# A change to a kernel

A Trainium2 kernel in Tile. Each change is traced through the code before it is run; then its result is given, and at the end why.

## The inputs

From the reference program:

~~~python
D_MODEL = 1024
BATCH = 1
SEQ = 512
DEPTH = 1
LRU_WIDTH = D_MODEL // 4
LRU_BLOCKS = 4
LRU_BLOCK_W = LRU_WIDTH // LRU_BLOCKS
LRU_CONV = 4
LRU_C = 8.0
GLA_HEADS = 4
GLA_DV = (D_MODEL // 4) // GLA_HEADS
GLA_DK = GLA_DV // 2
GLA_GATE_RANK = 16
GLA_TAU = 16.0
GLA_CHUNK = 64
MOBA_HEADS = 8
MOBA_DH = (D_MODEL // 2) // MOBA_HEADS
MOBA_BLOCK = 256
MOBA_TOPK = 3
MOBA_Q_CHUNK = 128
REL_BUCKETS = 32
REL_MAX_DIST = 128
D_FF = -(-8 * D_MODEL // (3 * 256)) * 256
GLA_QK_W = GLA_HEADS * GLA_DK
GLA_V_W = GLA_HEADS * GLA_DV
MOBA_W = MOBA_HEADS * MOBA_DH
D_MIX = LRU_WIDTH + GLA_V_W + MOBA_W
IN_SPLITS = (LRU_WIDTH, LRU_WIDTH, GLA_QK_W, GLA_QK_W, GLA_V_W, GLA_GATE_RANK, GLA_V_W, MOBA_W, MOBA_W, MOBA_W)
D_IN = sum(IN_SPLITS)
RMS_EPS = 1e-6
NEG_INF = -1e30
kernel_name = "hymba_rglru_gla_moba_sandwich"
_drawn_inputs = setup_inputs
def setup_inputs(seed: int = 0) -> dict:
    key = jax.random.key(seed)
    ks = jax.random.split(key, 24)
    f32 = jnp.float32
    L = DEPTH
    def nrm(k, shape, scale):
        return jax.random.normal(k, shape, f32) * scale
    u = jax.random.uniform(ks[12], (L, LRU_WIDTH), f32, 0.9, 0.999) ** (1.0 / LRU_C)
    return {
        'x': nrm(ks[0], (BATCH, SEQ, D_MODEL), 1.0),
        'pre_mix_norm': 1.0 + nrm(ks[1], (L, D_MODEL), 0.02),
        'post_mix_norm': 1.0 + nrm(ks[2], (L, D_MODEL), 0.02),
        'pre_ffn_norm': 1.0 + nrm(ks[3], (L, D_MODEL), 0.02),
        'post_ffn_norm': 1.0 + nrm(ks[4], (L, D_MODEL), 0.02),
        'w_in': nrm(ks[5], (L, D_MODEL, D_IN), D_MODEL ** -0.5),
        'w_out': nrm(ks[6], (L, D_MIX, D_MODEL), D_MIX ** -0.5),
        'lru_conv_w': nrm(ks[7], (L, LRU_CONV, LRU_WIDTH), LRU_CONV ** -0.5),
        'lru_conv_b': nrm(ks[8], (L, LRU_WIDTH), 0.01),
        'lru_wa': nrm(ks[9], (L, LRU_BLOCKS, LRU_BLOCK_W, LRU_BLOCK_W), LRU_BLOCK_W ** -0.5),
        'lru_ba': nrm(ks[10], (L, LRU_WIDTH), 0.01),
        'lru_wx': nrm(ks[11], (L, LRU_BLOCKS, LRU_BLOCK_W, LRU_BLOCK_W), LRU_BLOCK_W ** -0.5),
        'lru_bx': nrm(ks[13], (L, LRU_WIDTH), 0.01),
        'lru_lambda': jnp.log(u) - jnp.log1p(-u),
        'gla_gate_w2': nrm(ks[14], (L, GLA_GATE_RANK, GLA_QK_W), GLA_GATE_RANK ** -0.5),
        'gla_gate_b': nrm(ks[15], (L, GLA_QK_W), 0.01),
        'gla_norm': 1.0 + nrm(ks[16], (L, GLA_V_W), 0.02),
        'rel_bias': nrm(ks[17], (REL_BUCKETS, MOBA_HEADS), 0.2),
        'w_ffn_gate': nrm(ks[18], (L, D_MODEL, D_FF), D_MODEL ** -0.5),
        'w_ffn_up': nrm(ks[19], (L, D_MODEL, D_FF), D_MODEL ** -0.5),
        'w_ffn_down': nrm(ks[20], (L, D_FF, D_MODEL), D_FF ** -0.5),
    }
def setup_inputs(seed=0):
    import zlib
    import numpy as np
    out = dict(_drawn_inputs(seed))
    spreads = {}
    factors = {'post_mix_norm': 3.405,
     'pre_ffn_norm': 3.634,
     'post_ffn_norm': 17.602,
     'lru_ba': 64.0,
     'lru_bx': 64.0,
     'gla_gate_b': 8.0,
     'gla_norm': 4.248,
     'lru_conv_b': 4.052,
     'rel_bias': 3.23}
    for name, (base, spread) in spreads.items():
        noise = np.random.default_rng([zlib.crc32(name.encode()), seed]).standard_normal(out[name].shape)
        drawn = base * np.exp(spread * noise) if base else spread * noise
        out[name] = __import__('jax').numpy.asarray(drawn.astype(out[name].dtype))
    for name, factor in factors.items():
        out[name] = (out[name] * factor).astype(out[name].dtype)
    return out
~~~

## The kernel

This version passes the check below.

~~~python
from contextlib import ExitStack
import numpy as np
import concourse.bass as bass
import concourse.tile as tile
from concourse import mybir
from concourse._compat import with_exitstack
from concourse.masks import make_identity
F32 = mybir.dt.float32
F32R = mybir.dt.float32r
AF = mybir.ActivationFunctionType
ALU = mybir.AluOpType
AX = mybir.AxisListType
PSUM = bass.MemoryType.PSUM
DRAM = bass.MemoryType.DRAM
S = 512
D = 1024
DC = D // 128
NT = S // 128
DFF = 2816
NF = DFF // 128
EPS = 1e-6
NEG = -1e30
HEADS = 8
BUCKETS = 32
REL_MAX = 128
ZW = 383
WARM = (19, 0)
LRU_D = 8.7
LRU_E = 1.6
GLA_D = 3.9
GLA_0 = 1.0
LATE_LO = True
LOADS = (1, 2, 2, 4)
START = "S0 R0 C00 C01 T01 D0 B1 R1 T00 H00 W1 L00 C11 C10 M00 H01 T11 L01 S2 T10 R2 H10 L10 H11 M01 M10 L11 M11 C20 T20 C21 W2 B3 T21 H20 R3 L20 M02 H21 M12 M20 C30 T30 H30 C31 L21 M21 M22 L30 T31 M30 H31 L31 M31 M32"
Z_D = 11.2
QK_D = 0.0
ENG = {mybir.EngineType.PE}
FINE_ATT = True
FINE_LRU = True
SM_D = 2.9
NEXT_D = 0.3
PT_D = 2.1
PT_0 = 3.2
KV_A = 4.2
KV_B = 0.0
ON_D = 1.8
GLR_D = 3.9
KET_D = 5.3
LRU_S = 2.9
LRU_0 = 4.3
QB = 1
QKB = 2
SPR_D = 0.3
def bucket_starts():
    n = np.arange(S)
    nf = np.maximum(n, 1).astype(np.float32)
    half = BUCKETS // 2
    large = half + (np.log(nf / np.float32(half)) / np.float32(np.log(REL_MAX / half))
                    * np.float32(BUCKETS - half)).astype(np.int32)
    b = np.where(n < half, n, np.minimum(large, BUCKETS - 1))
    return [int(np.searchsorted(b, i)) for i in range(BUCKETS)] + [S]
class Weave:
    def __init__(self):
        self.now = 0.0
        self.side = []
    def add(self, gen, delay=0.0):
        self.side.append([self.now + delay, gen, None])
    def run(self):
        for item in list(self.side):
            while item[0] <= self.now and (item[2] is None or item[2]()):
                item[2] = None
                step = next(item[1], None)
                if step is None:
                    self.side.remove(item)
                    break
                if callable(step):
                    item[2] = step
                    continue
                self.now += step[0]
                item[0] = self.now + step[1]
                break
    def main(self, dur, fn):
        fn()
        self.now += dur
        self.run()
    def drain(self, idle=0.3):
        while self.side:
            self.now += idle
            self.run()
@with_exitstack
def tile_hybrid_layer(ctx: ExitStack, tc: tile.TileContext,
                      x, pre_mix_norm, post_mix_norm, pre_ffn_norm, post_ffn_norm, w_in, w_out,
                      conv_w, conv_b, wa, ba, wx, bx, lam, gate_w2, gate_b, gla_norm, rel_bias,
                      w_gate, w_up, w_down, out):
    nc = tc.nc
    V = nc.vector
    pool = lambda **k: ctx.enter_context(tc.tile_pool(**k))
    const = pool(name="const", bufs=1)
    wraw = pool(name="wraw", bufs=4)
    whl = pool(name="whl", bufs=4)
    small = pool(name="small", bufs=8)
    psum = pool(name="psum", bufs=4, space=PSUM)
    dram = pool(name="dram", bufs=1, space=DRAM)
    W = Weave()
    w_in, w_out, w_gate, w_up, w_down = (w[0] for w in (w_in, w_out, w_gate, w_up, w_down))
    def bank(tag):
        return psum.tile([128, 512], F32, name=tag, tag=tag)
    def split_psum(ph, hi, lo, scale=None):
        if scale is None:
            nc.scalar.activation(hi, ph, AF.Copy)
            V.tensor_tensor(out=lo, in0=ph, in1=hi.bitcast(F32), op=ALU.subtract)
        else:
            nc.scalar.activation(hi, ph, AF.Copy, scale=scale)
            V.scalar_tensor_tensor(out=lo, in0=ph, scalar=scale, in1=hi.bitcast(F32),
                                   op0=ALU.mult, op1=ALU.subtract)
    def split_sbuf(t, hi, lo, eng=None):
        nc.scalar.activation(hi, t, AF.Copy)
        (eng or V).tensor_tensor(out=lo, in0=t, in1=hi.bitcast(F32), op=ALU.subtract)
    def col_chunk(w, c0, nch, col, width):
        return w[c0 * 128:(c0 + nch) * 128, col:col + width].rearrange("(c p) n -> p c n", p=128)
    chunks = []
    def add(key, src, late=False):
        chunks.append((key, src, late))
    def add_cols(key, w, col, width=256, cuts=(4, 4)):
        c0 = 0
        for i, n in enumerate(cuts):
            add((key, i), col_chunk(w, c0, n, col, width))
            c0 += n
    GV_CUTS = (3, 3, 2)
    MV_CUTS = (2, 2, 2, 2)
    add_cols("gv", w_in, 768, 272, GV_CUTS)
    add_cols("lru_x", w_in, 0)
    add_cols("gqk", w_in, 512)
    add_cols("mq0", w_in, 1296)
    add_cols("mk0", w_in, 1808)
    add_cols("mv", w_in, 2320, 512, MV_CUTS)
    add_cols("mq1", w_in, 1552)
    add_cols("mk1", w_in, 2064)
    add_cols("lru_g", w_in, 256)
    add_cols("g_out", w_in, 1040)
    KORD = [4, 5, 0, 1, 2, 3, 6, 7]
    for i, k in enumerate(KORD):
        add(("wo", k), w_out[k * 128:(k + 1) * 128, :], i >= 4)
    for f in range(0, NF, 2):
        add_cols(("gate", f), w_gate, f * 128)
        add_cols(("up", f), w_up, f * 128)
    for f in range(NF):
        add(("down", f), w_down[f * 128:(f + 1) * 128, :])
    where = {c[0]: i for i, c in enumerate(chunks)}
    ready = {}
    state = dict(fine=True, load=0, split=0, ahead=0)
    late = {}
    def pump_load(n):
        while state["load"] < min(n, len(chunks)):
            key, src, _ = chunks[state["load"]]
            t = wraw.tile([128, 1024], F32, name="wraw")
            if len(src.shape) == 3:
                w = src.shape[1] * src.shape[2]
                dst = t[:, :w].rearrange("p (c n) -> p c n", c=src.shape[1])
            else:
                w = src.shape[1]
                dst = t[:, :w]
            nc.sync.dma_start(dst, src)
            ready[key] = (t, w, src.shape)
            state["load"] += 1
    def pump_split(n, eng=None):
        while state["split"] < min(n, len(chunks)):
            key, src, lt = chunks[state["split"]]
            if lt and "pool" not in late:
                break
            pump_load(state["split"] + 1)
            t, w, shp = ready[key]
            p = late["pool"] if lt else whl
            hi = p.tile([128, 1024], F32R, name="whi")
            lo = p.tile([128, 1024], F32R, name="wlo")
            for c in (slice(0, w // 2), slice(w // 2, w)) if state["fine"] else (slice(0, w),):
                split_sbuf(t[:, c], hi[:, c], lo[:, c], eng)
            if len(shp) == 3:
                hi, lo = (q[:, :w].rearrange("p (c n) -> p c n", c=shp[1]) for q in (hi, lo))
            ready[key] = (hi, lo)
            state["split"] += 1
    def get(key, ahead=None):
        i = where[key]
        ahead = state["ahead"] if ahead is None else ahead
        pump_split(i + 1)
        pump_load(i + 5)
        pump_split(i + 1 + ahead)
        return ready[key]
    mixp = tc.alloc_tile_pool(name="mixp", bufs=1, side="left")
    mixH = mixp.tile([128, 8, S], F32R, name="mixH")
    mixL = mixp.tile([128, 8, S], F32R, name="mixL")
    htp = tc.alloc_tile_pool(name="htp", bufs=1, side="left")
    hH = htp.tile([128, DC, S], F32R, name="hH")
    hL = htp.tile([128, DC, S], F32R, name="hL")
    sp = tc.alloc_tile_pool(name="startp", bufs=2, side="right")
    def rstd_of(ss, n, width):
        v = small.tile([128, 16], F32, name="rs")
        V.tensor_scalar(out=v[:, :n], in0=ss, scalar1=1.0 / width, scalar2=EPS, op0=ALU.mult, op1=ALU.add)
        o = small.tile([128, 16], F32, name="rstd")
        nc.gpsimd.tensor_tensor(out=o[:, :n], in0=v[:, :n], in1=mhalf[:, :n], op=ALU.pow)
        return o
    def square(t, pl, cs=slice(0, D)):
        junk = pl.tile([128, D], F32, name="nh")
        ss = small.tile([128, 1], F32, name="ss")
        nc.scalar.activation(junk[:, cs], xt[t][:, cs], AF.Square, accum_out=ss)
        return ss
    def transpose_half(t, h, dst_hi, dst_lo, half):
        p = bank("at")
        for c in range(4):
            cc = half * 4 + c
            nc.tensor.transpose(p[:, c * 128:(c + 1) * 128], h[:, cc * 128:(cc + 1) * 128], ident)
        pv = p.rearrange("p (c n) -> p c n", c=4)
        sl = (slice(None), slice(half * 4, half * 4 + 4), slice(t * 128, (t + 1) * 128))
        split_psum(pv, dst_hi[sl], dst_lo[sl])
    def post_norm(pl, po, xtile, g, dst=None):
        ss = small.tile([128, 2], F32, name="ss2")
        rs = small.tile([128, 2], F32, name="rs2")
        y = []
        for half in range(2):
            cs = slice(half * 512, (half + 1) * 512)
            junk = pl.tile([128, 512], F32, name="pj")
            nc.scalar.activation(junk, po[half], AF.Square, accum_out=ss[:, half:half + 1])
            if half == 0:
                V.tensor_scalar(out=ss[:, 0:1], in0=ss[:, 0:1], scalar1=EPS * D, scalar2=None, op0=ALU.add)
            else:
                V.tensor_scalar(out=rs[:, 0:1], in0=ss[:, 1:2], scalar1=ss[:, 0:1], scalar2=1.0 / D,
                                op0=ALU.add, op1=ALU.mult)
                nc.gpsimd.tensor_tensor(out=rs[:, 1:2], in0=rs[:, 0:1], in1=mhalf[:, :1], op=ALU.pow)
            yy = pl.tile([128, 512], F32, name="py")
            V.tensor_tensor(out=yy, in0=po[half], in1=g[:, cs], op=ALU.mult)
            y.append(yy)
        for half in range(2):
            cs = slice(half * 512, (half + 1) * 512)
            V.scalar_tensor_tensor(out=xtile[:, cs], in0=y[half], scalar=rs[:, 1:2], in1=xtile[:, cs],
                                   op0=ALU.mult, op1=ALU.add)
            if dst is not None:
                nc.sync.dma_start(dst[:, cs], xtile[:, cs])
    def mm3(ps, lh, ll, rh, rl, start, stop):
        nc.tensor.matmul(ps, lhsT=lh, rhs=rh, start=start, stop=False)
        nc.tensor.matmul(ps, lhsT=lh, rhs=rl, start=False, stop=False)
        nc.tensor.matmul(ps, lhsT=ll, rhs=rh, start=False, stop=stop)
    def unit_fm(ps, key, rh, rl, i, j, c, tok=slice(0, S)):
        hi, lo = get((key, i))
        cs = slice(j * 128, (j + 1) * 128)
        cc = 4 * i + c
        mm3(ps[j][:, tok], hi[:, c, cs], lo[:, c, cs], rh[:, cc, tok], rl[:, cc, tok], cc == 0, cc == DC - 1)
    def part_fm(ps, key, rh, rl, i, tok=slice(0, S), js=(0, 1)):
        for j in js:
            for c in range(4):
                W.main(0.645 * (tok.stop - tok.start) / S, lambda: unit_fm(ps, key, rh, rl, i, j, c, tok))
    def proj_fm(key):
        ps = [bank("mm") for _ in range(2)]
        for i in range(2):
            part_fm(ps, key, hH, hL, i)
        return ps
    def part_tm(o, key, width, cuts, t, i, late_lo=False):
        ts = slice(t * 128, (t + 1) * 128)
        c0 = sum(cuts[:i])
        def one(c, k):
            hi, lo = get((key, i))
            cc = c0 + c
            lhs, rhs = ((hH, hi), (hH, lo), (hL, hi))[k]
            nc.tensor.matmul(o, lhsT=lhs[:, cc, ts], rhs=rhs[:, c, :], start=cc == 0 and k == 0,
                             stop=cc == DC - 1 and k == 2)
        if late_lo:
            for k in range(3):
                for c in range(cuts[i]):
                    W.main(0.215 * width / S, lambda: one(c, k))
        else:
            for c in range(cuts[i]):
                def unit():
                    for k in range(3):
                        one(c, k)
                W.main(0.645 * width / S, unit)
    def proj_tm(key, width, cuts):
        ps = [bank("mm") for _ in range(NT)]
        for i in range(len(cuts)):
            for t in range(NT):
                part_tm(ps[t][:, :width], key, width, cuts, t, i)
        return ps
    HALVES = (slice(0, S // 2), slice(S // 2, S))
    xt = [sp.tile([128, D], F32, name=f"x{t}", bufs=1) for t in range(NT)]
    gsb = sp.tile([128, D], F32, name="gsb", bufs=1)
    for t, n in enumerate(LOADS):
        nc.sync.dma_start(xt[t], x[0, t * 128:(t + 1) * 128])
        if t == 0:
            nc.sync.dma_start(gsb, pre_mix_norm.broadcast_to([128, D]))
        pump_load(n)
    ident = const.tile([128, 128], F32)
    make_identity(nc, ident)
    mhalf = const.tile([128, 16], F32)
    nc.gpsimd.memset(mhalf, -0.5)
    NV = 19
    vcol = const.tile([128, NV], F32)
    vecs = {}
    def vec(name, j):
        c = vecs[name] + j
        return vcol[:, c:c + 1]
    pe_order = ctx.enter_context(tc.manual_schedule(engines=ENG))
    with tc.manual_schedule():
        wm = bank("mm")
        for i in range(WARM[0]):
            nc.tensor.transpose(wm[:, :128], ident, ident)
        for i in range(WARM[1]):
            nc.tensor.transpose(wm[:, :128], ident, ident)
        h = [sp.tile([128, D], F32, name=f"h{t}", bufs=1) for t in range(NT)]
        sums, rstd, tp, gv = {}, {}, {}, [bank("mm") for _ in range(NT)]
        def sq_act(t):
            sums[t] = square(t, sp)
        def sq_dve(t):
            junk = sp.tile([128, D], F32, name="nh")
            sums[t] = small.tile([128, 1], F32, name="ss")
            V.tensor_tensor_reduce(out=junk, in0=xt[t], in1=xt[t], op0=ALU.mult, op1=ALU.add,
                                   scale=1.0, scalar=0.0, accum_out=sums[t])
        def sq_both(t):
            a = square(t, sp, slice(0, D // 2))
            junk = sp.tile([128, D], F32, name="nh")
            b = small.tile([128, 1], F32, name="ss")
            cs = slice(D // 2, D)
            V.tensor_tensor_reduce(out=junk[:, cs], in0=xt[t][:, cs], in1=xt[t][:, cs], op0=ALU.mult, op1=ALU.add,
                                   scale=1.0, scalar=EPS * D, accum_out=b)
            sums[t] = (a, b)
        def rs(t):
            if isinstance(sums[t], tuple):
                a, b = sums[t]
                v = small.tile([128, 1], F32, name="ss")
                V.tensor_scalar(out=v, in0=a, scalar1=b, scalar2=1.0 / D, op0=ALU.add, op1=ALU.mult)
                rstd[t] = small.tile([128, 16], F32, name="rstd")
                nc.gpsimd.tensor_tensor(out=rstd[t][:, :1], in0=v, in1=mhalf[:, :1], op=ALU.pow)
            else:
                rstd[t] = rstd_of(sums[t], 1, D)
        def scale(t, half):
            cs = slice(half * 512, (half + 1) * 512)
            V.scalar_tensor_tensor(out=h[t][:, cs], in0=xt[t][:, cs], scalar=rstd[t][:, 0:1], in1=gsb[:, cs],
                                   op0=ALU.mult, op1=ALU.mult)
        def flip(t, half):
            p = tp[t, half] = bank("at")
            for c in range(4):
                cc = half * 4 + c
                nc.tensor.transpose(p[:, c * 128:(c + 1) * 128], h[t][:, cc * 128:(cc + 1) * 128], ident)
        def part(t, half):
            sl = (slice(None), slice(half * 4, half * 4 + 4), slice(t * 128, (t + 1) * 128))
            return tp[t, half].rearrange("p (c n) -> p c n", c=4), hH[sl], hL[sl]
        def hi(t, half):
            p, a, b = part(t, half)
            nc.scalar.activation(a, p, AF.Copy)
        def lo(t, half):
            p, a, b = part(t, half)
            V.tensor_tensor(out=b, in0=p, in1=a.bitcast(F32), op=ALU.subtract)
        def wsplit(i, eng):
            pump_split(i + 1, eng)
        def mm(t, i):
            part_tm(gv[t][:, :272], "gv", 272, GV_CUTS, t, i, LATE_LO)
        ops = dict(B=sq_both, S=sq_act, Q=sq_dve, R=rs, C=scale, T=flip, H=hi, L=lo, M=mm,
                   W=lambda i: wsplit(i, nc.gpsimd), D=lambda i: wsplit(i, V))
        for step in START.split():
            ops[step[0]](*(int(c) for c in step[1:]))
        state["ahead"] = 2
        state["fine"] = FINE_LRU
    sp.release()
    qkp = tc.alloc_tile_pool(name="qkp", bufs=1, side="right")
    vrow = const.tile([NV, 128], F32)
    r = 0
    for name, src, n in (("conv_w", conv_w, 8), ("conv_b", conv_b, 2), ("ba", ba, 2), ("bx", bx, 2),
                         ("lam", lam, 2), ("gate_b", gate_b, 1), ("gla_norm", gla_norm, 2)):
        if name == "conv_w":
            src = src[0].rearrange("w (a b) -> (w a) b", b=128)
        else:
            src = src.rearrange("o (a b) -> (o a) b", b=128)
        nc.sync.dma_start(vrow[r:r + n, :], src)
        vecs[name] = r
        r += n
    bdw = {}
    for nm, w in (("wa", wa), ("wx", wx)):
        t = htp.tile([128, 2, 128], F32, name=f"bd_{nm}")
        V.memset(t, 0.0)
        for half in range(2):
            nc.sync.dma_start(t[half * 64:(half + 1) * 64, :, half * 64:(half + 1) * 64],
                                w[0].rearrange("(j e) i o -> e i j o", e=2)[half])
        bdw[nm] = t
    gw2 = htp.tile([16, 128], F32, name="gw2")
    nc.sync.dma_start(gw2, gate_w2[0])
    pv = bank("at")
    nc.tensor.transpose(pv[:, :NV], vrow, ident[:NV, :NV])
    V.tensor_copy(vcol, pv[:, :NV])
    gp = tc.alloc_tile_pool(name="gp", bufs=1, side="right")
    def tg(shape=(128, S)):
        t = gp.tile([128, S + 3], F32, name="g", tag="g", bufs=12)
        if len(shape) == 3:
            return t[:, :shape[1] * shape[2]].rearrange("p (a b) -> p a b", a=shape[1])
        return t[:shape[0], :shape[1]]
    lamv = vcol[:, vecs["lam"]:vecs["lam"] + 2]
    sc = htp.tile([128, 16], F32, name="sc")
    e, z, z2, acc, m, w8, w4 = (sc[:, 2 * i:2 * i + 2] for i in range(7))
    lru_h = []
    vtok = gp.tile([128, NT, 256], F32, name="vtok")
    glr = gp.tile([128, NT, 16], F32, name="glr")
    rmask = htp.tile([128, 8, 64], F32, name="rmask")
    amask = htp.tile([128, 128], F32, name="amask")
    def softplus_lam():
        V.tensor_scalar(out=z, in0=lamv, scalar1=-1.0, scalar2=None, op0=ALU.mult)
        V.tensor_scalar(out=m, in0=z, scalar1=0.0, scalar2=None, op0=ALU.max)
        V.tensor_tensor(out=z, in0=lamv, in1=z, op=ALU.max)
        nc.scalar.activation(e, z, AF.Exp, scale=-1.0)
        V.tensor_scalar(out=z, in0=e, scalar1=2.0, scalar2=None, op0=ALU.add)
        V.reciprocal(z, z)
        V.tensor_tensor(out=z, in0=z, in1=e, op=ALU.mult)
        V.tensor_tensor(out=z2, in0=z, in1=z, op=ALU.mult)
        V.tensor_scalar(out=acc, in0=z2, scalar1=1.0 / 15, scalar2=1.0 / 13, op0=ALU.mult, op1=ALU.add)
        for d in (11, 9, 7, 5, 3, 1):
            V.tensor_tensor(out=acc, in0=acc, in1=z2, op=ALU.mult)
            V.tensor_scalar(out=acc, in0=acc, scalar1=1.0 / d, scalar2=None, op0=ALU.add)
        V.tensor_tensor(out=acc, in0=acc, in1=z, op=ALU.mult)
        V.scalar_tensor_tensor(out=m, in0=acc, scalar=2.0, in1=m, op0=ALU.mult, op1=ALU.add)
        V.tensor_scalar(out=w8, in0=m, scalar1=-8.0, scalar2=None, op0=ALU.mult)
        V.tensor_scalar(out=w4, in0=m, scalar1=4.0, scalar2=None, op0=ALU.mult)
    def lru_gen(ps):
        xcs, rs, us, las, lts = [], [], [], [], []
        for j in range(2):
            xp = tg((128, S + 3))
            V.memset(xp[:, 0:3], 0.0)
            nc.scalar.activation(xp[:, 3:], ps[j], AF.Copy)
            xc = tg()
            V.tensor_scalar(out=xc, in0=xp[:, 0:S], scalar1=vec("conv_w", j), scalar2=vec("conv_b", j),
                            op0=ALU.mult, op1=ALU.add)
            for w in range(1, 4):
                V.scalar_tensor_tensor(out=xc, in0=xp[:, w:w + S], scalar=vec("conv_w", 2 * w + j), in1=xc,
                                       op0=ALU.mult, op1=ALU.add)
            xcs.append(xc)
        softplus_lam()
        yield 0.0, LRU_D
        for j in range(2):
            pr, pi = bank("at"), bank("at")
            nc.tensor.matmul(pr, lhsT=bdw["wa"][:, j, :], rhs=xcs[j], start=True, stop=True)
            nc.tensor.matmul(pi, lhsT=bdw["wx"][:, j, :], rhs=xcs[j], start=True, stop=True)
            rr, u = tg(), tg()
            nc.scalar.activation(rr, pr, AF.Sigmoid, bias=vec("ba", j))
            nc.scalar.activation(u, pi, AF.Sigmoid, bias=vec("bx", j))
            V.tensor_tensor(out=u, in0=u, in1=xcs[j], op=ALU.mult)
            rs.append(rr)
            us.append(u)
            yield 1.71, LRU_S
        yield 0.0, LRU_E
        for j in range(2):
            a, tt = tg(), tg()
            nc.scalar.activation(a, rs[j], AF.Exp, scale=w8[:, j:j + 1])
            nc.scalar.activation(tt, rs[j], AF.Tanh, scale=w4[:, j:j + 1])
            las.append(a)
            lts.append(tt)
        for j in range(2):
            nc.scalar.activation(lts[j], lts[j], AF.Sqrt)
        for j in range(2):
            mult = tg()
            V.scalar_tensor_tensor(out=mult, in0=las[j], scalar=1.0, in1=lts[j], op0=ALU.add, op1=ALU.mult)
            V.memset(mult[:, 0:1], 1.0)
            V.tensor_tensor(out=us[j], in0=us[j], in1=mult, op=ALU.mult)
            hh = mixp.tile([128, S], F32, name=f"lruh{j}")
            V.tensor_tensor_scan(out=hh, data0=las[j], data1=us[j], initial=0.0, op0=ALU.mult, op1=ALU.add)
            lru_h.append(hh)
    got = {}
    ygla = []
    def gla_gen():
        pgl = bank("at")
        for t in range(NT):
            nc.tensor.transpose(pgl[:16, t * 128:(t + 1) * 128], glr[:, t, :], ident)
        glrT = tg((16, S))
        V.tensor_copy(glrT, pgl[:16, :])
        yield 0.43, GLR_D
        pz = bank("at")
        nc.tensor.matmul(pz, lhsT=gw2, rhs=glrT, start=True, stop=True)
        ga, gm, cum, e1 = tg(), tg(), tg(), tg()
        nc.scalar.activation(ga, pz, AF.Abs, bias=vec("gate_b", 0))
        V.tensor_scalar(out=gm, in0=pz, scalar1=vec("gate_b", 0), scalar2=0.0, op0=ALU.add, op1=ALU.min)
        nc.scalar.activation(ga, ga, AF.Exp, scale=-1.0)
        nc.scalar.activation(ga, ga, AF.Ln, bias=1.0)
        V.tensor_tensor(out=gm, in0=gm, in1=ga, op=ALU.subtract)
        V.tensor_tensor_scan(out=cum, data0=rmask.rearrange("p a b -> p (a b)"), data1=gm, initial=0.0,
                             op0=ALU.mult, op1=ALU.add)
        e2, e3 = tg(), tg()
        nc.scalar.activation(e1, cum, AF.Exp, scale=1.0 / 16)
        nc.scalar.activation(e2, cum, AF.Exp, scale=-1.0 / 16)
        cum3 = cum.rearrange("p (a b) -> p a b", b=64)
        V.tensor_tensor(out=e3.rearrange("p (a b) -> p a b", b=64),
                        in0=cum3[:, :, 63:64].to_broadcast([128, 8, 64]), in1=cum3, op=ALU.subtract)
        nc.scalar.activation(e3, e3, AF.Exp, scale=1.0 / 16)
        yield 0.86, Z_D
        yield lambda: "gqk" in got
        ps = got["gqk"]
        qd, kd, ke = tg(), tg(), tg()
        V.tensor_tensor(out=ke, in0=ps[1], in1=e3, op=ALU.mult)
        V.scalar_tensor_tensor(out=qd, in0=ps[0], scalar=32.0 ** -0.5, in1=e1, op0=ALU.mult, op1=ALU.mult)
        V.tensor_tensor(out=kd, in0=ps[1], in1=e2, op=ALU.mult)
        qdz = gp.tile([128, NT, 4, 128], F32, name="qdz")
        nc.gpsimd.memset(qdz, 0.0)
        for h in range(4):
            hs = slice(32 * h, 32 * h + 32)
            nc.scalar.activation(qdz[hs, :, h, :], qd[hs].rearrange("p (t n) -> p t n", t=NT), AF.Copy)
        yield 0.0, GLA_D
        pk = bank("at")
        for t in range(NT):
            nc.tensor.transpose(pk[:, t * 128:(t + 1) * 128], ke[:, t * 128:(t + 1) * 128], ident)
        ket = tg((128, NT, 128))
        nc.scalar.activation(ket.rearrange("p a b -> p (a b)"), pk, AF.Copy)
        stt = gp.tile([128, 8, 256], F32, name="stt")
        nc.gpsimd.memset(stt[:, 1:, :], 0.0)
        yield 0.43, KET_D
        def kv(c):
            t, cc = divmod(c, 2)
            pkv = bank("at")
            cs = slice(64 * cc, 64 * cc + 64)
            nc.tensor.matmul(pkv[:, :256], lhsT=ket[cs, t, :], rhs=vtok[cs, t, :], start=True, stop=True)
            for h in range(4):
                hs, vs = slice(32 * h, 32 * h + 32), slice(64 * h, 64 * h + 64)
                if c == 0:
                    V.tensor_copy(stt[hs, 1, vs], pkv[hs, vs])
                else:
                    V.scalar_tensor_tensor(out=stt[hs, c + 1, vs], in0=stt[hs, c, vs],
                                           scalar=e1[hs, 64 * c + 63:64 * c + 64], in1=pkv[hs, vs],
                                           op0=ALU.mult, op1=ALU.add)
        on = gp.tile([128, NT, 256], F32, name="on")
        for t in range(NT):
            pa = bank("at")
            ts = slice(t * 128, (t + 1) * 128)
            nc.tensor.matmul(pa, lhsT=kd[:, ts], rhs=qdz[:, t].rearrange("p a b -> p (a b)"),
                             start=True, stop=True)
            at = tg((128, 4, 128))
            V.tensor_tensor(out=at, in0=pa.rearrange("p (a b) -> p a b", a=4),
                            in1=amask[:, None, :].to_broadcast([128, 4, 128]), op=ALU.mult)
            kv(2 * t)
            yield 1.3, KV_A
            if 2 * t + 1 < 7:
                kv(2 * t + 1)
            po = bank("at")
            for h in range(4):
                vs = slice(64 * h, 64 * h + 64)
                nc.tensor.matmul(po[:, vs], lhsT=at[:, h, :], rhs=vtok[:, t, vs], start=h == 0, stop=False,
                                 skip_group_check=True)
            for cc in range(2):
                c = 2 * t + cc
                if c:
                    cs = slice(64 * cc, 64 * cc + 64)
                    nc.tensor.matmul(po[cs, :256], lhsT=qd[:, 64 * c:64 * c + 64], rhs=stt[:, c, :],
                                     start=False, stop=True, skip_group_check=True)
            sq = gp.tile([128, 256], F32, name="sq", bufs=2)
            nc.scalar.activation(sq, po[:, :256], AF.Square)
            ss = small.tile([128, 4], F32, name="ss4")
            V.tensor_reduce(out=ss, in_=sq.rearrange("p (a b) -> p a b", a=4), axis=AX.X, op=ALU.add)
            rstd = rstd_of(ss, 4, 64)
            V.tensor_tensor(out=on[:, t].rearrange("p (a b) -> p a b", a=4),
                            in0=po[:, :256].rearrange("p (a b) -> p a b", a=4),
                            in1=rstd[:, :4, None].to_broadcast([128, 4, 64]), op=ALU.mult)
            yield 2.2, KV_B
        yield 0.0, ON_D
        for j in range(2):
            p = bank("at")
            for t in range(NT):
                nc.tensor.transpose(p[:, t * 128:(t + 1) * 128], on[:, t, j * 128:(j + 1) * 128], ident)
            y = mixp.tile([128, S], F32, name=f"ygla{j}")
            nc.scalar.activation(y, p, AF.Copy, scale=vec("gla_norm", j))
            ygla.append(y)
            yield 0.43, 0.2
    nc.gpsimd.memset(rmask, 1.0)
    nc.gpsimd.memset(rmask[:, :, 0:1], 0.0)
    nc.gpsimd.memset(amask, 1.0)
    nc.gpsimd.affine_select(out=amask, in_=amask, pattern=[[1, 128]], compare_op=ALU.is_ge, fill=0.0,
                            base=0, channel_multiplier=-1)
    nc.gpsimd.memset(amask[0:64, 64:128], 0.0)
    starts = bucket_starts()
    relT = htp.tile([HEADS, BUCKETS], F32, name="relT")
    nc.sync.dma_start(relT, rel_bias.rearrange("b h -> h b"))
    rel31 = htp.tile([128, HEADS], F32, name="rel31")
    nc.sync.dma_start(rel31, rel_bias[BUCKETS - 1:BUCKETS, :].broadcast_to([128, HEADS]))
    for t in (relT, rel31):
        nc.gpsimd.tensor_scalar(out=t, in0=t, scalar1=-1.0, scalar2=None, op0=ALU.mult)
    brev = htp.tile([HEADS, ZW], F32, name="brev")
    nc.gpsimd.memset(brev[:, 256:ZW], -NEG)
    for b in range(BUCKETS):
        lo, hi = starts[b], min(starts[b + 1], 256)
        if hi > lo:
            nc.gpsimd.tensor_copy(brev[:, 256 - hi:256 - lo],
                                  relT[:, b:b + 1].to_broadcast([HEADS, hi - lo]))
    bscr = dram.tile([HEADS, 128, ZW], F32, name="bscr")
    nc.gpsimd.dma_start(bscr, brev[:, None, :].to_broadcast([HEADS, 128, ZW]))
    def spread(dst, e, row, src):
        es = slice(64 * e, 64 * e + 64)
        nc.sync.dma_start(dst[64 * row:64 * row + 64, e, :].bitcast(F32), src[es].bitcast(F32))
    def spread_gen(dst, hi, lo):
        for e in range(2):
            spread(dst, e, e, hi)
            spread(dst, e, 1 - e, lo)
        yield 0.0, 0.0
    def evac_q(ps):
        o = []
        for j in range(2):
            hi = qkp.tile([128, S], F32R, name="qh", bufs=QB)
            lo = qkp.tile([128, S], F32R, name="ql", bufs=QB)
            split_psum(ps[j], hi, lo, -0.125)
            qs = qkp.tile([128, 2, S], F32R, name="qs", bufs=QKB)
            W.add(spread_gen(qs, hi, lo), SPR_D)
            o.append(qs)
        return o
    def evac_k(ps):
        o = []
        for j in range(2):
            hi = qkp.tile([128, S], F32R, name="kh", bufs=QB)
            lo = qkp.tile([128, S], F32R, name="kl", bufs=QKB)
            split_psum(ps[j], hi, lo)
            ks = qkp.tile([128, 2, S], F32R, name="ks", bufs=QKB)
            W.add(spread_gen(ks, hi, hi), SPR_D)
            o.append((ks, lo))
        return o
    for t in range(NT):
        V.tensor_copy(glr[:, t, :], gv[t][:, 256:272])
        nc.scalar.activation(vtok[:, t, :], gv[t][:, :256], AF.Copy)
    W.add(gla_gen(), GLA_0)
    W.add(lru_gen(proj_fm("lru_x")), LRU_0)
    W.run()
    got["gqk"] = proj_fm("gqk")
    qk = {}
    q0 = evac_q(proj_fm("mq0"))
    qk[0] = list(zip(q0, evac_k(proj_fm("mk0"))))
    psv = proj_tm("mv", 512, MV_CUTS)
    assert len(ygla) == 2, W.now
    W.drain()
    gp.release()
    ap = tc.alloc_tile_pool(name="ap", bufs=1, side="right")
    v2 = ap.tile([128, NT, HEADS, 128], F32R, name="v2")
    for t in range(NT):
        split_psum(psv[t].rearrange("p (h d) -> p h d", h=HEADS), v2[:, t, :, 0:64], v2[:, t, :, 64:128])
    trev = {}
    def load_trev(h):
        t = ap.tile([128, S], F32, name="trev", bufs=2)
        nc.gpsimd.tensor_copy(t[:, 0:256], rel31[:, h:h + 1].to_broadcast([128, 256]))
        nc.gpsimd.dma_start(t[:, 256:512], bass.AP(tensor=bscr.tensor, offset=bscr.offset + h * 128 * ZW + 127,
                                                   ap=[[ZW - 1, 128], [1, 256]]))
        trev[h] = t
    cur = {}
    done = set()
    def att_gen(h):
        g, j, e = h // 4, (h // 2) % 2, h % 2
        yield lambda: g in qk
        qs, (ks, kl) = qk[g][j]
        es = slice(64 * e, 64 * e + 64)
        if h not in trev:
            load_trev(h)
        if h + 1 < HEADS:
            load_trev(h + 1)
        T = trev.pop(h)
        P = []
        rsum = small.tile([128, 4], F32, name="rsum")
        rr = small.tile([128, 4], F32, name="rr")
        for t in range(NT):
            n = 128 * (t + 1)
            ts = slice(t * 128, (t + 1) * 128)
            s = bank("at")
            nc.tensor.matmul(s[:, :n], lhsT=qs[:, e, ts], rhs=ks[:, e, :n], start=True, stop=False)
            nc.tensor.matmul(s[:, :n], lhsT=qs[es, e, ts], rhs=kl[es, :n], start=False, stop=True)
            pt = ap.tile([128, n], F32, name=f"P{t}", bufs=2)
            mx = small.tile([128, 1], F32, name="mx")
            V.tensor_tensor_reduce(out=pt, in0=s[:, :n], in1=T[:, S - n:], op0=ALU.add, op1=ALU.min,
                                   scale=1.0, scalar=3.0e38, accum_out=mx)
            nc.scalar.activation(pt, pt, AF.Exp, scale=-1.0, bias=mx, accum_out=rsum[:, t:t + 1])
            V.reciprocal(rr[:, t:t + 1], rsum[:, t:t + 1])
            V.tensor_scalar(out=pt, in0=pt, scalar1=rr[:, t:t + 1], scalar2=None, op0=ALU.mult)
            P.append(pt)
            yield 0.107 * (t + 1), QK_D if t < NT - 1 else SM_D
        if h + 1 < HEADS:
            W.add(att_gen(h + 1), NEXT_D)
        po = bank("at")
        prev = None
        def av(kt, hi, lo):
            n = S - 128 * kt
            o = po[:, kt * 128:]
            nc.tensor.matmul(o, lhsT=v2[:, kt, h, :], rhs=hi[:, :n], start=kt == 0, stop=False)
            nc.tensor.matmul(o, lhsT=v2[:, kt, h, :], rhs=lo[:, :n], start=False, stop=kt == NT - 1)
            return 2 * n / 2400.0
        for kt in range(NT):
            n = S - 128 * kt
            p = bank("at")
            for t in range(kt, NT):
                nc.tensor.transpose(p[:, (t - kt) * 128:(t - kt + 1) * 128],
                                    P[t][:, kt * 128:(kt + 1) * 128], ident)
            hi = ap.tile([128, S], F32R, name="ph", bufs=3)
            lo = ap.tile([128, S], F32R, name="pl", bufs=3)
            split_psum(p[:, :n], hi[:, :n], lo[:, :n])
            d = 0.107 * (NT - kt)
            if prev:
                d += av(*prev)
            prev = (kt, hi, lo)
            yield d, PT_D if kt else PT_0
        d = av(*prev)
        if e == 0:
            cur["yt"] = ap.tile([128, S], F32, name="yt", bufs=2)
        yt = cur["yt"]
        ol = ap.tile([64, S], F32, name="ol", bufs=1)
        nc.scalar.activation(ol, po[64:128, :], AF.Copy)
        V.tensor_tensor(out=yt[es, :], in0=po[0:64, :], in1=ol, op=ALU.add)
        if e == 1:
            split_sbuf(yt, mixH[:, 4 + h // 2, :], mixL[:, 4 + h // 2, :])
        done.add(h)
        yield d, 0.0
    def set_qk():
        qk[1] = list(zip(q1, k1))
        yield 0.0, 0.0
    load_trev(0)
    state["fine"] = FINE_ATT
    W.add(att_gen(0), 0.5)
    q1 = evac_q(proj_fm("mq1"))
    k1 = evac_k(proj_fm("mk1"))
    W.add(set_qk(), SPR_D + 0.5)
    def gate_mix(ps, func, other, j0):
        for j in range(2):
            gl = ap.tile([128, S], F32, name="gl", bufs=1)
            nc.scalar.activation(gl, ps[j], func)
            V.tensor_tensor(out=gl, in0=gl, in1=other[j], op=ALU.mult)
            split_sbuf(gl, mixH[:, j0 + j, :], mixL[:, j0 + j, :])
    gate_mix(proj_fm("lru_g"), AF.Gelu_apprx_tanh, lru_h, 0)
    gate_mix(proj_fm("g_out"), AF.Silu, ygla, 2)
    htp.release()
    late["pool"] = tc.alloc_tile_pool(name="wlate", bufs=4, side="left")
    po = {}
    def wo_unit(t, i):
        k = KORD[i]
        while k >= 4 and not {2 * (k - 4), 2 * (k - 4) + 1} <= done:
            W.now += 0.3
            W.run()
        ts = slice(t * 128, (t + 1) * 128)
        hi, lo = get(("wo", k))
        for half in range(2):
            cs = slice(half * 512, (half + 1) * 512)
            W.main(0.645, lambda: mm3(po[t][half], mixH[:, k, ts], mixL[:, k, ts], hi[:, cs], lo[:, cs],
                                      i == 0, i == 7))
    for t in range(2):
        po[t] = [bank("mm"), bank("mm")]
        for i in range(6):
            wo_unit(t, i)
    W.drain()
    ap.release()
    qkp.release()
    gains = tc.alloc_tile_pool(name="gains", bufs=2, side="right")
    g2 = gains.tile([128, D], F32, name="gain")
    nc.sync.dma_start(g2, post_mix_norm.broadcast_to([128, D]))
    xres = tc.alloc_tile_pool(name="xres", bufs=1, side="right")
    xt = []
    for t in range(NT):
        a = xres.tile([128, D], F32, name=f"xr{t}")
        nc.sync.dma_start(a, x[0, t * 128:(t + 1) * 128])
        xt.append(a)
    h2p = tc.alloc_tile_pool(name="h2p", bufs=1, side="right")
    h2H = h2p.tile([128, DC, S], F32R, name="h2H")
    h2L = h2p.tile([128, DC, S], F32R, name="h2L")
    np_ = tc.alloc_tile_pool(name="np", bufs=2, side="right")
    g3 = gains.tile([128, D], F32, name="gain")
    nc.sync.dma_start(g3, pre_ffn_norm.broadcast_to([128, D]))
    hn = {}
    def tr(t):
        for half in range(2):
            transpose_half(t, hn[t], h2H, h2L, half)
    def norms(t):
        post_norm(np_, po[t], xt[t], g2)
        rs = rstd_of(square(t, np_), 1, D)
        hn[t] = np_.tile([128, D], F32, name="hn")
        V.scalar_tensor_tensor(out=hn[t], in0=xt[t], scalar=rs[:, 0:1], in1=g3, op0=ALU.mult, op1=ALU.mult)
    for t in range(2):
        for i in range(6, 8):
            wo_unit(t, i)
        norms(t)
    for t in range(2, NT):
        po[t] = [bank("mm"), bank("mm")]
        for i in range(8):
            if i == 4 and t == 2:
                tr(0)
            if i == 7 and t == 2:
                tr(1)
            if i == 7 and t == 3:
                tr(2)
            wo_unit(t, i)
        norms(t)
    pss0 = {nm: [bank(tag), bank(tag)] for nm, tag in (("gate", "mm"), ("up", "at"))}
    for tok in HALVES:
        for nm in ("gate", "up"):
            for i in range(2):
                if tok is HALVES[0] and nm == "up" and i == 1:
                    tr(NT - 1)
                part_fm(pss0[nm], (nm, 0), h2H, h2L, i, tok)
    np_.release()
    late["pool"].release()
    mixp.release()
    state["fine"] = False
    g4 = gains.tile([128, D], F32, name="gain")
    nc.sync.dma_start(g4, post_ffn_norm.broadcast_to([128, D]))
    atp = tc.alloc_tile_pool(name="atp", bufs=1, side="left")
    aH = atp.tile([128, NF, S], F32R, name="aH")
    aL = atp.tile([128, NF, S], F32R, name="aL")
    fp = tc.alloc_tile_pool(name="fp", bufs=2, side="left")
    for f in range(0, NF, 2):
        pss = pss0
        if f:
            pss = {nm: [bank(tag), bank(tag)] for nm, tag in (("gate", "mm"), ("up", "at"))}
            for nm in ("gate", "up"):
                for i in range(2):
                    part_fm(pss[nm], (nm, f), h2H, h2L, i)
        for j in range(2):
            sg = fp.tile([128, S], F32, name="sg")
            nc.scalar.activation(sg, pss["gate"][j], AF.Silu)
            V.tensor_tensor(out=sg, in0=pss["up"][j], in1=sg, op=ALU.mult)
            split_sbuf(sg, aH[:, f + j, :], aL[:, f + j, :])
    fp.release()
    h2p.release()
    op = tc.alloc_tile_pool(name="op", bufs=2, side="right")
    po = [[bank(tg_), bank(tg_)] for tg_ in ("mm", "mm", "at", "at")]
    LAST = 4
    def down(f, t, halves=(0, 1)):
        hi, lo = get(("down", f))
        ts = slice(t * 128, (t + 1) * 128)
        for half in halves:
            cs = slice(half * 512, (half + 1) * 512)
            mm3(po[t][half], aH[:, f, ts], aL[:, f, ts], hi[:, cs], lo[:, cs], f == 0, f == NF - 1)
    for f in range(NF - LAST):
        for t in range(NT):
            down(f, t)
    for t in range(NT):
        for fs in ((NF - LAST, NF - 1), (NF - 1, NF)) if t == 0 else ((NF - LAST, NF),):
            for half in range(2):
                for f in range(*fs):
                    down(f, t, (half,))
        post_norm(op, po[t], xt[t], g4, out[0, t * 128:(t + 1) * 128])
    op.release()
    xres.release()
    gains.release()
    atp.release()
_INS = ['x', 'pre_mix_norm', 'post_mix_norm', 'pre_ffn_norm', 'post_ffn_norm', 'w_in', 'w_out',
        'lru_conv_w', 'lru_conv_b', 'lru_wa', 'lru_ba', 'lru_wx', 'lru_bx', 'lru_lambda',
        'gla_gate_w2', 'gla_gate_b', 'gla_norm', 'rel_bias', 'w_ffn_gate', 'w_ffn_up', 'w_ffn_down']
_OUTS = [((1, 512, 1024), 'float32')]
def kernel(**inputs):
    import concourse.bacc as _bacc
    from concourse.bass_utils import run_bass_kernel_spmd as _run
    nc = _bacc.Bacc("TRN2", target_bir_lowering=False, num_devices=1)
    arrays, args = {}, []
    for name in _INS:
        a = np.ascontiguousarray(inputs[name])
        arrays[f"in_{name}_dram"] = a
        args.append(nc.dram_tensor(f"in_{name}_dram", a.shape, mybir.dt.from_np(a.dtype),
                                   kind="ExternalInput").ap())
    for i, (shape, dtype) in enumerate(_OUTS):
        args.append(nc.dram_tensor(f"out_{i}_dram", shape, mybir.dt.from_np(np.dtype(dtype)),
                                   kind="ExternalOutput").ap())
    with tile.TileContext(nc) as tc:
        tile_hybrid_layer(tc, *args)
    r = _run(nc, [arrays], core_ids=[0])
    return r.results[0]["out_0_dram"]
~~~

## The check

Each version is built for the chip and then run in the instruction-level simulator with its race detector on. The run must end, and the outputs must be finite and agree with the reference within bounds. A version can fail by a data race, a semaphore race, a deadlock, NaN or inf, wrong values, a read of memory that it has not written, or a refusal by the build. The simulator fills memory that was never written with NaN and refuses most reads of bytes that still belong to an earlier tile. Tile gives a tile its slot at its first write; tiles of one tag take their slots in the order in which the code first writes them, while other ready work may be reordered; a deadlock over slots is found when the kernel is built. The race detector takes semaphore waits and drains, with what follows from them, as order. Queue order serves between TensorE's matmuls and transposes, except in the row-tile case below; on another engine it does not order a compute instruction's write after an earlier compute instruction's read, whatever the distance. It also counts as data races, when nothing orders them, two engines on one PSUM bank and 32-partition quadrant, reads included; two matmuls from different row tiles of one tiling mode into one bank and quadrant; and two Pool instructions in which different Q7 cores both read or both write the same 16 partitions, the cores being counted from each operand's start partition. A wait on an engine's compute instruction covers its earlier compute instructions. Most reads of SBUF or PSUM bytes last written under another tensor's name are refused, padding included.

## Change 1, to the kernel above

~~~diff
--- before.py
+++ after.py
@@ -359,6 +359,7 @@
         state["fine"] = FINE_LRU
     sp.release()
     qkp = tc.alloc_tile_pool(name="qkp", bufs=1, side="right")
+    kz = [qkp.tile([128, 2, S], F32R, name=f"kz{j}") for j in range(2)]
     vrow = const.tile([NV, 128], F32)
     r = 0
     for name, src, n in (("conv_w", conv_w, 8), ("conv_b", conv_b, 2), ("ba", ba, 2), ("bx", bx, 2),
@@ -384,6 +385,11 @@
     nc.tensor.transpose(pv[:, :NV], vrow, ident[:NV, :NV])
     V.tensor_copy(vcol, pv[:, :NV])
     gp = tc.alloc_tile_pool(name="gp", bufs=1, side="right")
+    scrH = mixH.rearrange("p a b -> p (a b)").bitcast(F32)
+    scrL = mixL.rearrange("p a b -> p (a b)").bitcast(F32)
+    stt = scrH[:, :2048].rearrange("p (a b) -> p a b", a=8)
+    qdz = scrH[:, 2048:].rearrange("p (t h n) -> p t h n", t=NT, h=4)
+    vz = scrL[:, :2048].rearrange("p (t c n) -> p t c n", t=NT, c=2)
     def tg(shape=(128, S)):
         t = gp.tile([128, S + 3], F32, name="g", tag="g", bufs=12)
         if len(shape) == 3:
@@ -490,8 +496,6 @@
         V.tensor_tensor(out=ke, in0=ps[1], in1=e3, op=ALU.mult)
         V.scalar_tensor_tensor(out=qd, in0=ps[0], scalar=32.0 ** -0.5, in1=e1, op0=ALU.mult, op1=ALU.mult)
         V.tensor_tensor(out=kd, in0=ps[1], in1=e2, op=ALU.mult)
-        qdz = gp.tile([128, NT, 4, 128], F32, name="qdz")
-        nc.gpsimd.memset(qdz, 0.0)
         for h in range(4):
             hs = slice(32 * h, 32 * h + 32)
             nc.scalar.activation(qdz[hs, :, h, :], qd[hs].rearrange("p (t n) -> p t n", t=NT), AF.Copy)
@@ -501,22 +505,22 @@
             nc.tensor.transpose(pk[:, t * 128:(t + 1) * 128], ke[:, t * 128:(t + 1) * 128], ident)
         ket = tg((128, NT, 128))
         nc.scalar.activation(ket.rearrange("p a b -> p (a b)"), pk, AF.Copy)
-        stt = gp.tile([128, 8, 256], F32, name="stt")
-        nc.gpsimd.memset(stt[:, 1:, :], 0.0)
         yield 0.43, KET_D
-        def kv(c):
-            t, cc = divmod(c, 2)
+        def kv(t):
             pkv = bank("at")
-            cs = slice(64 * cc, 64 * cc + 64)
-            nc.tensor.matmul(pkv[:, :256], lhsT=ket[cs, t, :], rhs=vtok[cs, t, :], start=True, stop=True)
-            for h in range(4):
-                hs, vs = slice(32 * h, 32 * h + 32), slice(64 * h, 64 * h + 64)
-                if c == 0:
-                    V.tensor_copy(stt[hs, 1, vs], pkv[hs, vs])
-                else:
-                    V.scalar_tensor_tensor(out=stt[hs, c + 1, vs], in0=stt[hs, c, vs],
-                                           scalar=e1[hs, 64 * c + 63:64 * c + 64], in1=pkv[hs, vs],
-                                           op0=ALU.mult, op1=ALU.add)
+            nc_ = 2 if t < NT - 1 else 1
+            nc.tensor.matmul(pkv[:, :256 * nc_], lhsT=ket[:, t, :],
+                             rhs=vz[:, t, :nc_].rearrange("p c n -> p (c n)"), start=True, stop=True)
+            for c in range(2 * t, 2 * t + nc_):
+                for h in range(4):
+                    hs, vs = slice(32 * h, 32 * h + 32), slice(64 * h, 64 * h + 64)
+                    ps = pkv[hs, 256 * (c % 2) + 64 * h:256 * (c % 2) + 64 * h + 64]
+                    if c == 0:
+                        V.tensor_copy(stt[hs, 1, vs], ps)
+                    else:
+                        V.scalar_tensor_tensor(out=stt[hs, c + 1, vs], in0=stt[hs, c, vs],
+                                               scalar=e1[hs, 64 * c + 63:64 * c + 64], in1=ps,
+                                               op0=ALU.mult, op1=ALU.add)
         on = gp.tile([128, NT, 256], F32, name="on")
         for t in range(NT):
             pa = bank("at")
@@ -526,10 +530,8 @@
             at = tg((128, 4, 128))
             V.tensor_tensor(out=at, in0=pa.rearrange("p (a b) -> p a b", a=4),
                             in1=amask[:, None, :].to_broadcast([128, 4, 128]), op=ALU.mult)
-            kv(2 * t)
-            yield 1.3, KV_A
-            if 2 * t + 1 < 7:
-                kv(2 * t + 1)
+            kv(t)
+            yield 1.72 if t < NT - 1 else 1.3, KV_A
             po = bank("at")
             for h in range(4):
                 vs = slice(64 * h, 64 * h + 64)
@@ -549,7 +551,7 @@
             V.tensor_tensor(out=on[:, t].rearrange("p (a b) -> p a b", a=4),
                             in0=po[:, :256].rearrange("p (a b) -> p a b", a=4),
                             in1=rstd[:, :4, None].to_broadcast([128, 4, 64]), op=ALU.mult)
-            yield 2.2, KV_B
+            yield 1.75, KV_B
         yield 0.0, ON_D
         for j in range(2):
             p = bank("at")
@@ -559,6 +561,8 @@
             nc.scalar.activation(y, p, AF.Copy, scale=vec("gla_norm", j))
             ygla.append(y)
             yield 0.43, 0.2
+    for scr in (vz, qdz, stt[:, 1:, :], kz[0].bitcast(F32), kz[1].bitcast(F32)):
+        nc.gpsimd.memset(scr, 0.0)
     nc.gpsimd.memset(rmask, 1.0)
     nc.gpsimd.memset(rmask[:, :, 0:1], 0.0)
     nc.gpsimd.memset(amask, 1.0)
@@ -603,15 +607,20 @@
         o = []
         for j in range(2):
             hi = qkp.tile([128, S], F32R, name="kh", bufs=QB)
-            lo = qkp.tile([128, S], F32R, name="kl", bufs=QKB)
-            split_psum(ps[j], hi, lo)
+            nc.scalar.activation(hi, ps[j], AF.Copy)
+            for e in range(2):
+                es = slice(64 * e, 64 * e + 64)
+                V.tensor_tensor(out=kz[j][es, e, :], in0=ps[j][es, :], in1=hi[es, :].bitcast(F32), op=ALU.subtract)
             ks = qkp.tile([128, 2, S], F32R, name="ks", bufs=QKB)
             W.add(spread_gen(ks, hi, hi), SPR_D)
-            o.append((ks, lo))
+            o.append((ks, kz[j]))
         return o
     for t in range(NT):
         V.tensor_copy(glr[:, t, :], gv[t][:, 256:272])
         nc.scalar.activation(vtok[:, t, :], gv[t][:, :256], AF.Copy)
+        for c in range(2):
+            cs = slice(64 * c, 64 * c + 64)
+            nc.gpsimd.tensor_copy(vz[cs, t, c, :], vtok[cs, t, :])
     W.add(gla_gen(), GLA_0)
     W.add(lru_gen(proj_fm("lru_x")), LRU_0)
     W.run()
@@ -654,7 +663,7 @@
             ts = slice(t * 128, (t + 1) * 128)
             s = bank("at")
             nc.tensor.matmul(s[:, :n], lhsT=qs[:, e, ts], rhs=ks[:, e, :n], start=True, stop=False)
-            nc.tensor.matmul(s[:, :n], lhsT=qs[es, e, ts], rhs=kl[es, :n], start=False, stop=True)
+            nc.tensor.matmul(s[:, :n], lhsT=qs[:, e, ts], rhs=kl[:, e, :n], start=False, stop=True)
             pt = ap.tile([128, n], F32, name=f"P{t}", bufs=2)
             mx = small.tile([128, 1], F32, name="mx")
             V.tensor_tensor_reduce(out=pt, in0=s[:, :n], in1=T[:, S - n:], op0=ALU.add, op1=ALU.min,
~~~

### Trace

1. Hunks in order.
- `kz`: two tiles [128, 2, 512] F32R in `qkp`, tags `kz0` and `kz1`, one slot each.
- `scrH`, `scrL`: F32 views of `mixH` and `mixL`, carved into `stt`, `qdz`, `vz`.
- `gla_gen`: the `qdz` and `stt` tiles and their memsets leave `gp`. `kv(t)` becomes one K=128 matmul per t, over 512 columns (256 at t=3).
- Yields: 1.72 or 1.3, then 1.75.
- A Pool memset loop over `vz`, `qdz`, `stt[:, 1:, :]`, `kz[0]`, `kz[1]`.
- `evac_k`: tag `kl` goes, and DVE writes `kz[j][es, e, :]`.
- Eight Pool copies from `vtok` to `vz`.
- Score matmul: `qs[:, e, ts]` against `kl[:, e, :n]`.

2. View shapes. `mixH` has 8*512 = 4096 elements a partition. `scrH[:, :2048]` with a=8 gives b=256, the old `stt` shape. `scrH[:, 2048:]` is 4*4*128 = 2048, which is `qdz`. `vz` is 4*2*256 = 2048. The two halves of `scrH` are disjoint, and all indices stay inside.

3. Do the final contents of `mixH` and `mixL` meet the scratch? Their writers are `split_sbuf(yt, ...)` and `gate_mix`. Both are traced after `assert len(ygla) == 2` and `W.drain()`, by which point every scratch reader has been traced. The views carry the same tensor's name, so Tile sees the write after those reads.

4. `kv` by hand.
- t=0: `nc_`=2, `pkv[:, :512]` is exactly one 2 KiB bank. The loop takes c=0 (columns 0 to 255, writes `stt[.,1,.]`) and c=1 (columns 256 to 511, writes `stt[.,2,.]`).
- t=1: c=2,3 write stt 3 and 4.
- t=3: `nc_`=1, c=6 writes stt 7.

Readers use `stt[:, c, :]` for c=1..7. c=2t+1 comes from `kv(t)`'s first half, traced before `po`. Off-diagonal blocks are zero from the memset. `vz[:, t, c]` is nonzero only on partitions 64c to 64c+63, so the K=128 sum equals the old K=64 sum. The values hold.

5. Score operand. `qs[:, e]` holds q hi on rows `es` and q lo on the other 64. `kz[j][:, e]` holds k lo on rows `es` and zero elsewhere. The product is hi times lo, as before. `ps[j][es]`, `hi[es]` and the output share start quadrants 0 or 2, and only one input is in PSUM. Legal.

6. `kz` has one slot per j and is written for both groups. Is the second `evac_k` traced before heads 0 to 3 have read the first contents? Run the weave from `W.add(att_gen(0), 0.5)`, now=0, with each main unit adding 0.645.
- Head 0: scores at units 1 to 4 of mq1, now 3.65, resumes at 6.55. Unit 9 (6.875) adds head 1, due 7.175.
- Head 1: scores at units 10 to 13, now 11.70, due 14.60. mq1 ends at 14.17.
- mk1 unit 1 (14.815) adds head 2, which scores at units 2 to 5 and ends at 19.96, due 22.86.
- Unit 9 (23.18) adds head 3, which scores at units 10, 11, 12 and 13 and ends near 28.3.

Units 14 to 16 follow, then `evac_k(proj_fm("mk1"))`. All group 0 reads precede the overwrite by three units, and the tile tracker orders the DVE write behind them. Head 4 waits on `g in qk`.

7. Pool copies. `vz[cs, t, 1, :]` starts at partition 64, so its cores count from there: core 0 takes partitions 64 to 79. A 128-partition Pool instruction gives those partitions to core 4.
- Before the copies: the `vz` memset is a write to the same tile, a dependence that Tile records. The `bscr` DMA must also wait for the `brev` copies.
- After the copies: the first Pool instruction in code order is the `pow` of `rstd_of` at t=0. It follows a DVE result, which follows PE's read of `vz[:, 0]`. The t=3 copy, `vz[64:128, 3, 1, :]`, is not in that chain.

Whether Tile adds a wait between Pool instructions on different tiles does not show in the printed lines. This stays a possible race, not a certain one.

8. dtype. `kz[0].bitcast(F32)` is memset as F32 and read as F32R; the zero bits are the same either way. Whether a builder check objects is not visible, and the Trainium skill does not say.

9. Space. `gp` lost 16 KiB, but `gp` is released before `ap` opens, while `qkp` lives on with 4096 bytes more. Does the attention phase still fit? In bytes per partition:
- const: 512 + 64 + 76 + 512 = 1164.
- wraw: 4*4096 = 16384. whl: 8*4096 = 32768.
- small, unpadded: rs 512, rstd 512, ss 32, ss2 64, rs2 64, ss4 128, rsum 128, rr 128, mx 32 = 1600.
- mixp: 2*16384 + 4*2048 = 40960.
- htp: 32768 + 2048 (bd) + 512 + 64 + 2048 + 512 + 128 + 32 + 1532 = 39644. It is released only after both `gate_mix` calls.
- qkp: qh, ql, kh 6144; qs 8192; ks 8192; kz 8192 = 30720. Before the change it was 26624.
- ap: v2 16384, trev 4096, P 2*(512+1024+1536+2048) = 10240, ph 6144, pl 6144, yt 4096, ol 2048, gl 2048 = 51200.

Running sum: 1164+16384+32768+1600 = 51916; +40960 = 92876; +39644 = 132520; +30720 = 163240; +51200 = 214440.

10. Limit. The Trainium skill's SBUF page gives 224 KiB active less 16 KiB of descriptor scratch, about 208 KiB = 212992 bytes. The new sum exceeds it by 1448 bytes, and padding of the small tiles only adds to that.

Cross-check on the passing code: its attention phase is 210344. Its `gp` phase is 132520 + 26624 + 51600 (g 24720, vtok 4096, glr 256, qdz 8192, stt 8192, on 4096, sq 2048) = 210744. Both are under 212992, so the count agrees with a version that builds.

11. Can any member of the sum be absent? `gp.release()` precedes `ap`. `qkp.release()` comes after `ap.release()`. `mixp` and `htp` are both open, and the const, wraw, whl and small pools last the whole kernel. Nothing drops out.

12. Weighing. The arithmetic of the rewrite and the single-slot `kz` both hold. The Pool copies starting at partition 64 are a possible race, met only in simulation. The space overrun is met first, at build, on every schedule: `ap` beside the enlarged `qkp` does not fit in 208 KiB. The remaining doubt is whether the allocator's limit is exactly that figure. The forecast is a refusal by the build for lack of SBUF.

Verdict before the run: the build refuses it (chance of passing: 16 in 100).

### Result

The version was refused by the build.

~~~text
ValueError: Not enough space for pool "ap" with 50 kb per partition, max_allocated=0 in MemoryType.SB. There was 47.21875 kb per partition left
  Pool allocated at kernel.py:635
  line 859, in kernel: tile_hybrid_layer(tc, *args)
~~~

## Trying a fix

Steps 9 and 10 found it: `ap` asks 50 kb, 51200 bytes, and 47.21875 kb, 48352, are left, short by 2848. Doubling `kl` into `kz` set it off. `rmask` and `brev`, needed only before `gp.release()`, occupy 3584 bytes of `htp`; moving them to `gp` covers this.

~~~diff
--- before.py
+++ after.py
@@ -402,5 +402,5 @@
     vtok = gp.tile([128, NT, 256], F32, name="vtok")
     glr = gp.tile([128, NT, 16], F32, name="glr")
-    rmask = htp.tile([128, 8, 64], F32, name="rmask")
+    rmask = gp.tile([128, 8, 64], F32, name="rmask")
     amask = htp.tile([128, 128], F32, name="amask")
     def softplus_lam():
@@ -577,5 +577,5 @@
     for t in (relT, rel31):
         nc.gpsimd.tensor_scalar(out=t, in0=t, scalar1=-1.0, scalar2=None, op0=ALU.mult)
-    brev = htp.tile([HEADS, ZW], F32, name="brev")
+    brev = gp.tile([HEADS, ZW], F32, name="brev")
     nc.gpsimd.memset(brev[:, 256:ZW], -NEG)
     for b in range(BUCKETS):
~~~

The room before `ap` becomes 48352 + 3584 = 51936 bytes against 51200, 736 to spare. The `gp` phase keeps its total, and both tiles have their last reader traced before `gp.release()`. The later `wlate` phase is about 4 KiB below the limit. The remaining risk is step 7: the Pool copies of `vz` starting at partition 64 may race with a later `pow` on other cores, which the build refusal would have hidden. Chance of passing: 62 in 100.

The patched version was refused by the build.

~~~text
DOES NOT COMPILE: [INTERNAL_ERROR] [NCC_INLA001] Unhandled exception with message: === BIR verification failed ===
Reason: Instruction output is consumed by FP32r matmult I-2127 but is not rounded to FP32r
Instruction: I-694
Opcode: Activation
Instruction Source: (Activation: I-694)Source Kernel "kernel:"File "kernel.py",line 501
Output index: 0
Argument AP:
Access Pattern: [[4096,32],[512,4],[1,128]]
Offset: 2048
Memory Location: {mixH_75}@SB<0,69664>(128x16384)#Internal DebugInfo: <mixH_75||[128, 8, 512]>
[cut]
~~~

### A second try, on top of the first

The space fault is gone; one it hid now shows. The build says Activation I-694 writes `mixH_75` unrounded while FP32r matmul I-2127 reads it. Offset 2048, 32 partitions and pattern [512,4],[1,128] are `qdz[hs, :, h, :]` for h=0. The change made `qdz` an F32 view of `mixH`, which `mm3` later reads as F32R; rewriting the bytes first did not satisfy the verifier. The message is cut. `stt`, and `vz` in `mixL`, carry the same slip. The scratch needs its own F32 tensors: three `gp` tiles add 24576 bytes to 198456, past 212992. F32 tiles sharing the tags of `mixH` and `mixL` cost nothing, and a rounding Copy can zero `kz`.

~~~diff
--- before.py
+++ after.py
@@ -188,6 +188,4 @@
         return ready[key]
     mixp = tc.alloc_tile_pool(name="mixp", bufs=1, side="left")
-    mixH = mixp.tile([128, 8, S], F32R, name="mixH")
-    mixL = mixp.tile([128, 8, S], F32R, name="mixL")
     htp = tc.alloc_tile_pool(name="htp", bufs=1, side="left")
     hH = htp.tile([128, DC, S], F32R, name="hH")
@@ -386,6 +384,6 @@
     V.tensor_copy(vcol, pv[:, :NV])
     gp = tc.alloc_tile_pool(name="gp", bufs=1, side="right")
-    scrH = mixH.rearrange("p a b -> p (a b)").bitcast(F32)
-    scrL = mixL.rearrange("p a b -> p (a b)").bitcast(F32)
+    scrH = mixp.tile([128, 8 * S], F32, name="scrH", tag="mixH")
+    scrL = mixp.tile([128, 8 * S], F32, name="scrL", tag="mixL")
     stt = scrH[:, :2048].rearrange("p (a b) -> p a b", a=8)
     qdz = scrH[:, 2048:].rearrange("p (t h n) -> p t h n", t=NT, h=4)
@@ -562,6 +560,8 @@
             ygla.append(y)
             yield 0.43, 0.2
-    for scr in (vz, qdz, stt[:, 1:, :], kz[0].bitcast(F32), kz[1].bitcast(F32)):
+    for scr in (vz, qdz, stt[:, 1:, :]):
         nc.gpsimd.memset(scr, 0.0)
+    for j in range(2):
+        nc.scalar.activation(kz[j], vz[:, :2].rearrange("p t c n -> p t (c n)"), AF.Copy)
     nc.gpsimd.memset(rmask, 1.0)
     nc.gpsimd.memset(rmask[:, :, 0:1], 0.0)
@@ -633,4 +633,6 @@
     W.drain()
     gp.release()
+    mixH = mixp.tile([128, 8, S], F32R, name="mixH", tag="mixH")
+    mixL = mixp.tile([128, 8, S], F32R, name="mixL", tag="mixL")
     ap = tc.alloc_tile_pool(name="ap", bufs=1, side="right")
     v2 = ap.tile([128, NT, HEADS, 128], F32R, name="v2")
~~~

No F32 write then goes to a tensor that an F32R matmul reads. All scratch accesses are traced before the first write of `mixH` or `mixL`, so the shared slots should not deadlock, and all eight chunks are written before they are read. Pool sizes stay the same. The copies into `kz` read `vz` while it is zero. The Pool race of step 7, on partitions 64 and up, remains the main risk. Chance of passing: 64 in 100.

The patched version passed the check.

The run confirms both repairs together: the pools fit, and the F32 tiles on the tags of `mixH` and `mixL` build; no chip ran it. It cures the fault; only Pool zeroing of `kz` is given up. "No F32 write then goes to a tensor that an F32R matmul reads" is false: `spread` still writes `qs` and `ks` by DMA through `bitcast(F32)`.

## Why change 1 failed

Two rules decide the case. The pools open together must fit in a partition; the Trainium skill's SBUF page gives about 208 KiB usable. Before the change 1248 bytes were left over beside `ap`. The build's verifier also wants an Activation's write to be rounded where an F32R matmul consumes its tensor. Before the change `qdz` and `stt` were F32 tiles of their own. The patch cures both faults for the check.

On a chip. The build refuses this version, so no program exists and nothing reaches a chip.

The trace in hindsight. The forecast named the first refusal rightly; steps 9 and 10 decided it. Step 10's 1448 follows from sizes it marks unpadded. Padding to 32 bytes explains 1240 of the 1400 bytes between it and the message: `small` 1216, `vcol` 20, `brev` 4. The remaining 160 are not explained by printed lines.

A second fault lay behind it. Step 3 asked only whether contents and order meet, and its remark that the views carry the same tensor's name holds; that shared name is also what set the unrounded F32 write against the F32R matmul. Step 8 came nearest, with its doubt about a builder check, but only for the zeros of `kz`. The patched version writes them by a rounding Copy.

Step 12 holds for the space, and its doubt about the limit is settled for this case. Step 7's possible race did not show: the patched version keeps those Pool copies and passed with the race detector on.

To carry over. When a change adds tiles to a pool that outlives the pool it relieves, add up in bytes, padding included, each later phase in which the enlarged pool is still open. When it borrows a tensor as scratch, check the dtype of its later readers as well as the order.
